# A change to a kernel

A Trainium2 kernel in Tile. Each change is traced through the code before it is run; then its result is given, and at the end why.

## The inputs

From the reference program:

~~~python
D_MODEL = 1024
BATCH = 1
SEQ = 256
DEPTH = 2
N_MIXERS = 2
N_HGRN_LAYERS = (DEPTH + 1) // 2
N_DSA_LAYERS = DEPTH // 2
HGRN_EXPAND = 128
HGRN_HEADS = D_MODEL // HGRN_EXPAND
HGRN_DK = HGRN_EXPAND
HGRN_DV = D_MODEL // HGRN_HEADS
HGRN_CHUNK = 32
ATT_HEADS = 16
ATT_HEAD_DIM = D_MODEL // ATT_HEADS
ATT_KV_HEADS = 2
ATT_GROUP = ATT_HEADS // ATT_KV_HEADS
IDX_HEADS = 8
IDX_HEAD_DIM = 64
TOPK_MAX = 256
Q_BLOCK = 128
DSA_SPLITS = (ATT_HEADS * ATT_HEAD_DIM, ATT_KV_HEADS * ATT_HEAD_DIM, ATT_KV_HEADS * ATT_HEAD_DIM,
              IDX_HEADS * IDX_HEAD_DIM, IDX_HEAD_DIM, IDX_HEADS)
DSA_IN_WIDTH = sum(DSA_SPLITS)
REL_BUCKETS = 32
REL_MAX_DIST = 128
D_FF = 2816
CONV_WIDTH = 3
EPS = 1e-6
NEG_BIG = -1e30
TINY = 1e-30
N_EVEN = (DEPTH + 1) // 2
N_ODD = DEPTH // 2
N_NORMS = 6
D_FF_2 = ((8 * D_MODEL // 3 + 127) // 128) * 128
FFN_RES = 0.5
SB_HEADS = 8
SB_HEAD_DIM = 64
SB_WIDTH = SB_HEADS * SB_HEAD_DIM
SB_BLOCK = 128
CONV_CH = D_MODEL // 2
def setup_inputs(seed=0):
    out = dict(first_inputs(seed))
    for name, value in second_inputs(seed + 1).items():
        if name != "x":
            out[name + "_2"] = value
    return out
def setup_inputs(seed=0):
    import zlib
    import numpy as np
    out = dict(_drawn_inputs(seed))
    spreads = {}
    factors = {'gla_b_gate_2': 8.0}
    for name, (base, spread) in spreads.items():
        noise = np.random.default_rng([zlib.crc32(name.encode()), seed]).standard_normal(out[name].shape)
        drawn = base * np.exp(spread * noise) if base else spread * noise
        out[name] = __import__('jax').numpy.asarray(drawn.astype(out[name].dtype))
    for name, factor in factors.items():
        out[name] = (out[name] * factor).astype(out[name].dtype)
    return out
~~~

## The kernel

This version passes the check below. Parts that the changes do not touch are left out, as marked.

~~~python
from contextlib import ExitStack
import numpy as np
import concourse.bass as bass
import concourse.tile as tile
from concourse import mybir
from concourse._compat import with_exitstack
F32 = mybir.dt.float32
F32R = mybir.dt.float32r
I32 = mybir.dt.int32
AF = mybir.ActivationFunctionType
OP = mybir.AluOpType
AX = mybir.AxisListType
PSUM = bass.MemoryType.PSUM
D = 1024
T = 256
NK = D // 128
DFF = 2816
NF = DFF // 128
EPS = 1e-6
TINY = 1e-30
NEG = -1e30
# ... lines 22 to 27 stand in the diff
    off = 0
    for name, n in (
        ("attn_norm", 16), ("ffn_norm", 16), ("final_norm", 8), ("norm_g_2", 96),
        ("hgrn_gate_norm", 1), ("hgrn_lower_bounds", 8),
        ("ffn_conv_w", 264), ("ffn_conv_b", 88),
        ("conv_dw_w_2", 124), ("conv_dw_b_2", 4), ("conv_ln_g_2", 4), ("conv_ln_b_2", 4),
        ("gla_b_gate_2", 4), ("gla_norm_g_2", 2),
    ):
        PARAMS[name] = (off, n)
        off += n
    return off
NPAR = _param_cols()
class Weights:
    def __init__(self, nc, ctx, tc, chunks, raw_bufs=3, bufs=4, ahead=3):
        self.nc = nc
        self.chunks = chunks
        self.raw_pool = ctx.enter_context(tc.tile_pool(name="wraw", bufs=raw_bufs))
        self.pool = ctx.enter_context(tc.tile_pool(name="wsplit", bufs=bufs))
        self.raw_bufs = raw_bufs
        self.ahead = ahead
        self.raw = {}
        self.out = {}
        self.n_raw = 0
        self.pieces = []
        self.open = None
        self.pool_cols = 0
        self.n_split = 0
        self.pos = 0
    def _load(self):
        if self.n_raw < len(self.chunks):
            c = self.n_raw
            t = self.raw_pool.tile([128, CW], F32, tag="raw", name=f"raw{c}")
            self.nc.sync.dma_start(t[:, :self.chunks[c].shape[-1]], self.chunks[c])
            self.raw[c] = t
            self.n_raw += 1
    def _queue(self):
        c = self.n_split
        if c >= len(self.chunks):
            return
        self.n_split += 1
        while self.n_raw <= c:
            self._load()
        hi = self.pool.tile([128, CW], F32R, tag="whi", name=f"whi{c}")
        lo = self.pool.tile([128, CW], F32R, tag="wlo", name=f"wlo{c}")
        self.out[c] = (hi, lo)
        for i in range(2):
            self.pieces.append((c, i))
    def _low(self):
# ... lines 76 to 80 left out
        raw = self.raw[c]
# ... lines 82 to 89 left out
        if i == 1:
            self.raw.pop(c)
            self._load()
    def piece(self):
# ... lines 94 to 96 left out
        c, i = self.pieces.pop(0)
# ... lines 98 to 101 left out
    def flush(self, low=False):
        while self.pieces:
# ... lines 104 to 106 left out
    def catch_up(self):
        while self.pieces and self.pieces[0][0] <= self.pos + 1:
# ... lines 109 to 112 left out
            t = self.raw[c] = self.raw_pool.tile([128, CW], F32, tag="raw", name=f"raw{c}")
# ... lines 114 to 117 left out
    def get(self):
        c = self.pos
        self.pos += 1
        while self.n_split <= c:
            self._queue()
        while self.pieces and self.pieces[0][0] <= c:
# ... lines 124 to 127 left out
        return self.out.pop(c)
@with_exitstack
def kernel_body(ctx: ExitStack, tc: tile.TileContext, a: dict, out: bass.AP, stop=None, dbg=None):
# ... lines 131 to 139 left out
    def add(name, *idx):
# ... lines 141 to 143 left out
        for c in range(w.shape[0]):
            chunks.append(w[c])
# ... lines 146 to 171 left out
    for _ in start:
# ... lines 173 to 182 left out
    class Stat:
        def __init__(self):
            self.n = 0
        def add(self, src, last=False, scale=1.0):
# ... lines 187 to 190 left out
            else:
                sq = sm.tile([128, T], F32, tag="sq", name="sq", bufs=3)
                S.activation(sq, src, AF.Square, scale=scale)
                if last:
                    self.parts.append(sq)
# ... lines 196 to 207 left out
        def sums(self):
            pss = [axp.tile([128, 512], F32, tag="ax", name="ps_st") for _ in range(2)]
# ... lines 210 to 279 left out
    def split_x(kb, gain):
        S.activation(xh[:, kb], hT[:, kb], AF.Copy, scale=gain[:, kb:kb + 1])
        V.scalar_tensor_tensor(xl[:, kb], hT[:, kb], gain[:, kb:kb + 1], xh[:, kb].bitcast(F32), OP.mult, OP.subtract)
# ... lines 283 to 286 left out
    def mm_tile():
        i = lent.pop(0)
        lent.append(i)
        return mmp[i].tile([128, 2, T], F32, tag="mm", name="mm")
    def run_b(nch, nk, mh, ml, evac, sides=(), single=False, first=None, tiles=16, last=False, lead=False, lag=False):
        ps = None
        behind = []
        def work(b, ps):
            g = evac(b, ps[:, 0]) if single else evac(b - 1, ps)
            if lag:
                next(g)
                for _ in range(2):
# ... lines 299 to 301 left out
                behind.append(g)
            else:
                for _ in g:
                    W.piece()
        c0 = 0
        if first or lead:
# ... lines 308 to 312 left out
            if first and first.begun:
                w, t, joined = first.begun
                later.append([3, joined])
                ws, pss, b0 = [w], [t], 1
            while len(ws) < c0:
                ws.append(W.get())
            while 2 * len(pss) < nb:
                pss.append(mm_tile())
# ... lines 321 to 336 left out
            for i, t in enumerate(pss):
                b = 2 * i + (not single)
                later.append([(1 if early else 3) + i, lambda b=b, t=t: work(b, t)])
        for c in range(c0, nch):
# ... lines 341 to 355 left out
            if not lag or c < nch - 1:
                W.flush()
        if lag:
            drain(behind)
            W.flush()
    def run_o(oh, ol, after, sides=(), gain=None):
        pss = [mm_tile() for _ in range(4)]
        for c in range(4):
# ... lines 364 to 368 left out
            if c == 2 or kk and gain is None:
                W.pool_cols = 512
                W.flush(low=True)
            for j in range(16):
# ... lines 373 to 376 left out
                PE.matmul(o, hi[:, w], oh[kk][:, k], start=kk == 0 and k == 0 and b % 2 == 0, stop=False)
                PE.matmul(o, hi[:, w], ol[kk][:, k], start=False, stop=False)
                PE.matmul(o, lo[:, w], oh[kk][:, k], start=False, stop=kk == 1 and k == 3 and b % 2 == 1)
                if k == 3:
                    step(sides)
                    if not kk and gain is not None:
                        split_x(b, gain)
                    if kk and b % 2:
                        for _ in evac(b - 1, pss[b // 2]):
# ... lines 386 to 396 left out
    def run_a(nch, evac, sides=()):
        for c in range(nch):
            hi, lo = W.get()
            ps = mm_tile()
            for tt in range(2):
# ... lines 402 to 410 left out
                if tt == 1:
                    for _ in evac(c, ps):
# ... lines 413 to 419 left out
    def drain(sides):
        while sides:
            step(sides)
    def staggered(gens):
        live = []
        gens = list(gens)
        while gens or live:
            if gens:
                live.append(gens.pop(0))
# ... lines 429 to 432 left out
    def alternate(gens):
        gens = list(gens)
        while gens:
            g = gens.pop(0)
            if next(g, "end") != "end":
                gens.append(g)
# ... lines 439 to 443 left out
    def after_plain(gain, pool):
        stat = Stat()
        def evac(b, ps):
# ... lines 447 to 450 left out
            for i, _ in bs:
                split_x(i, gain)
            for i, _ in bs:
# ... lines 454 to 456 left out
    def new_x(gain, buf, update, update_g, begun):
        stat = Stat()
        def hi(b):
            for i in (b, b + 1):
                S.activation(xh[:, i], hT[:, i], AF.Copy, scale=gain[:, i:i + 1])
        def lo(b):
            for i in (b, b + 1):
                V.scalar_tensor_tensor(xl[:, i], hT[:, i], gain[:, i:i + 1], xh[:, i].bitcast(F32), OP.mult, OP.subtract)
        def lo_g(b):
            hg = sm.tile([128, 2, T], F32, tag="hg2", name="hg", bufs=1)
            for i in (b, b + 1):
                S.activation(hg[:, i - b], hT[:, i], AF.Copy, scale=gain[:, i:i + 1])
# ... lines 469 to 483 left out
    def after_norm(post, gain, pool, split=True):
        stat = Stat()
        fg = pool.tile([128, NK, T], F32, name="fg")
        if gain is not None:
# ... lines 488 to 490 left out
            V.tensor_tensor(pg, post, gain, OP.mult)
        rest = []
        def parts(bs):
            if gain is not None:
# ... lines 495 to 498 left out
        def evac(b, ps):
# ... lines 500 to 504 left out
            if gain is not None:
# ... lines 506 to 509 left out
            else:
                rest.append(lambda: parts(bs))
            yield
            if gain is not None and split:
                for i in ((0, 1), (2,), (3,), (4,), (5,), (6,), (7,), ())[b]:
                    split_x(i, gain)
        def finish():
            if gain is not None:
# ... lines 518 to 538 left out
            def update(b, e=V, r=rp, n=2):
                for c in range(b, b + 2, n):
# ... lines 541 to 544 left out
                    if gain is None:
                        nc.sync.dma_start(out[:, s], hT[:, s])
            if gain is None:
# ... lines 548 to 556 left out
            return new_x(gain, fg, lambda b: update(b, n=1 if b == 0 else 2), lambda b: update(b, G, rb), (w, psa, joined))
        return evac, finish
    def after_final(norm, gain, pool):
        stat, stat2 = Stat(), Stat()
        ng = sm.tile([128, NK], F32, tag="pg", name="pg", bufs=2)
        V.tensor_tensor(ng, norm, gain, OP.mult)
# ... lines 563 to 570 left out
        return evac, lambda: FinalScale(stat, stat2, norm)
    def ffn(r, after, conv=None):
        with tc.tile_pool(name="ffn", bufs=1, reuse_waits="tile") as fp, ExitStack() as up:
            ft = up.enter_context(tc.tile_pool(name="fft", bufs=2, reuse_waits="tile"))
            hh = fp.tile([128, NF, T], F32R, name="hh")
            hl = fp.tile([128, NF, T], F32R, name="hl")
            if conv is not None:
                us = [ft.tile([128, 2, T + 2], F32, name=f"u{i}", bufs=1) for i in range(3)]
                for u in us:
                    G.memset(u[:, :, 0:2], 0.0)
            def evac_conv(b, ps):
                j = b // 2
                u = us[j % 3]
                def w(i, k):
                    return pcol("ffn_conv_w", (conv * 3 + k) * 2 * NF + i * NF + j)
                V.tensor_tensor(u[:, :, 2:], ps, bc(r.rb, 2), OP.mult)
                for i in range(2):
                    S.activation(ps[:, i], u[:, i, 2:], AF.Identity, bias=pcol("ffn_conv_b", conv * 2 * NF + i * NF + j), scale=w(i, 2))
                yield
                y = ft.tile([128, 2, T], F32, tag="y", name="y")
                for i in range(2):
                    V.scalar_tensor_tensor(ps[:, i], u[:, i, 1:T + 1], w(i, 1), ps[:, i], OP.mult, OP.add)
                for i in range(2):
                    V.scalar_tensor_tensor(y[:, i], u[:, i, 0:T], w(i, 0), ps[:, i], OP.mult, OP.add)
                yield
                s = ft.tile([128, T], F32, tag="s", name="s")
                S.activation(s, y[:, 0], AF.Silu)
                G.tensor_tensor(s, s, y[:, 1], OP.mult)
                split2(hh[:, j], hl[:, j], s, G)
            def evac_glu(b, ps):
                j = b // 2
                u = ft.tile([128, 2, T], F32, tag="y", name="y")
                V.tensor_tensor(u, ps, bc(r.rb, 2), OP.mult)
                yield
                s = ft.tile([128, T], F32, tag="s", name="s")
                S.activation(s, u[:, 0], AF.Silu)
                G.tensor_tensor(s, s, u[:, 1], OP.mult)
                yield
                split2(hh[:, j], hl[:, j], s, G)
            W.pool_cols = 0
            run_b(22, NK, xh, xl, evac_glu if conv is None else evac_conv, first=r, lag=conv is not None)
            up.close()
            W.pool_cols = 0
            evac, finish = after(fp)
            run_b(11, NF, hh, hl, evac, single=True, last=True)
            return finish()
# ... lines 617 to 622 stand in the diff
                for tt in range(2):
                    c = slice(tt * 128, (tt + 1) * 128)
                    PE.matmul(ps[:, ((h - g) * 2 + tt) * 128:][:, :128], KE[:, h, c], QE[:, h, c], start=True, stop=True)
            for h in (g, g + 1):
                V.tensor_tensor(AT[:, h, 0:256].rearrange("p (a t) -> p a t", a=2),
                                ps[:, (h - g) * 256:][:, :256].rearrange("p (a t) -> p a t", a=2), bc(ident, 2), OP.mult)
        V.tensor_tensor(QE, QE, Ft, OP.mult)
        yield
        for li, m in enumerate(LEVELS):
            nb = 128 // m
            ps = axp.tile([128, 512], F32, tag="ax", name="ps_lv")
            for h in range(nh):
                for tt in range(2):
                    q = QE[:, h, tt * 128:(tt + 1) * 128].rearrange("p (b e m) -> p b e m", e=2, m=m)[:, :, 1]
                    PE.matmul(ps[:, (h * 2 + tt) * 64:][:, :64].rearrange("p (b m) -> p b m", m=m),
                              KE[:, h, tt * 128:(tt + 1) * 128], q, start=True, stop=True)
            q4 = QE.rearrange("p h (b e m) -> p (h b) e m", e=2, m=m)
            k4 = KE.rearrange("p h (b e m) -> p (h b) e m", e=2, m=m)
            f4 = Ft.rearrange("p h (b e m) -> p (h b) e m", e=2, m=m)
            fe = f4[:, :, 0, m - 1:m]
            fo = f4[:, :, 1, m - 1:m]
            G.tensor_tensor(k4[:, :, 0], k4[:, :, 0], fo.to_broadcast([128, nh * nb, m]), OP.mult)
            V.tensor_tensor(q4[:, :, 1], q4[:, :, 1], fe.to_broadcast([128, nh * nb, m]), OP.mult)
            if m < 64:
                G.tensor_tensor(fo, fo, fe, OP.mult)
            mk = lmask[:, li * 128:(li + 1) * 128].rearrange("p (b m) -> p b m", m=m)
            dst = AT[:, :, 0:256].rearrange("p h (b e m) -> p h b e m", e=2, m=m)[:, :, :, 1]
            src = ps[:, :nh * 128].rearrange("p (h b m) -> p h b m", h=nh, m=m)
            for h in range(nh):
                V.copy_predicated(dst[:, h], mk, src[:, h])
            yield
        ps = axp.tile([128, 512], F32, tag="ax", name="ps_x")
        for h in range(nh):
# ... lines 656 to 667 stand in the diff
            c = i * 2 * dv
            PE.matmul(ps[:, c:c + dv], at[:, 0:128], I[:, 0, vs], start=True, stop=True)
            PE.matmul(ps[:, c + dv:c + 2 * dv], at[:, 256:384], I[:, 0, vs], start=True, stop=False)
            PE.matmul(ps[:, c + dv:c + 2 * dv], at[:, 128:256], I[:, 1, vs], start=False, stop=True)
        S.activation(o.rearrange("p a v -> p (a v)"), ps, AF.Copy)
        for k in range(w):
            sq = pool.tile([128, dv], F32, tag="osq", name="osq", bufs=2)
            S.activation(sq, o[:, k], AF.Square, accum_out=ss[:, k:k + 1])
        yield
        y = rstd([ss], w, dv)
# ... lines 678 to 698 stand in the diff
            for tt in range(2):
                S.activation(dst[:, tt, c * 256:(c + 1) * 256], ps[:, tt], AF.Copy, scale=r.y[:, tt:tt + 1])
                yield
        return evac
    def evac_scaled(dst, r, b0=0):
        def evac(b, ps):
            V.tensor_tensor(dst[:, b + b0:b + b0 + 2], ps, bc(r.rb, 2), OP.mult)
            yield
        return evac
    def hgrn(r, after):
        W.pool_cols = POOL['hgrn']
        with ExitStack() as ctx2:
            p = ctx2.enter_context(tc.tile_pool(name="hg", bufs=1, reuse_waits="tile"))
            lmask = p.tile([128, 7 * 128], I32, name="lmask")
            nc.scalar.dma_start(lmask, a["lmask"])
            lb = p.tile([128, 8], F32, name="lb")
            lbm = p.tile([128, 8], F32, name="lbm")
            e = p.tile([128, 8], F32, name="lbe")
            s = pcol("hgrn_lower_bounds", 0, 8)
            V.tensor_tensor(e, s, s, OP.subtract)
            S.activation(lb, e, AF.Exp)
            V.reciprocal(lbm, lb)
            V.tensor_tensor(e, lb, lbm, OP.mult)
            V.tensor_tensor(lb, e, e, OP.subtract)
            V.tensor_scalar(lbm, lb, -1.0, 1.0, OP.mult, OP.add)
            I = p.tile([128, 2, D], F32, name="I")
            Gt = p.tile([128, 8, T], F32, name="Gt")
            AT = [p.tile([128, 4, 384], F32, name=f"AT{i}") for i in range(2)]
            Ft, Q, K = [None] * 2, [None] * 2, [None] * 2
            lv = [ctx2.enter_context(ExitStack()) for _ in range(2)]
            for i in (1, 0):
                lp = lv[i].enter_context(tc.tile_pool(name=f"hgl{i}", bufs=1, reuse_waits="tile"))
                Ft[i], Q[i], K[i] = (lp.tile([128, 4, T], F32, name=f"{n}{i}") for n in "FQK")
            def evac_f(b, ps):
                t = p.tile([128, 2, T], F32, tag="ft", name="ft", bufs=2)
                V.tensor_tensor(t, ps, bc(r.rb, 2), OP.mult)
                yield
                f, k, c = Ft[b // 4], K[b // 4], b % 4
                S.activation(f[:, c:c + 2], t, AF.Sigmoid)
                S.activation(k[:, c:c + 2], t, AF.Sigmoid, scale=-1.0)
                for i in range(2):
                    m, l = lbm[:, b + i:b + i + 1], lb[:, b + i:b + i + 1]
                    V.tensor_scalar(f[:, c + i], f[:, c + i], m, l, OP.mult, OP.add)
                    V.tensor_scalar(k[:, c + i], k[:, c + i], m, None, OP.mult)
                V.tensor_scalar(f[:, c:c + 2], f[:, c:c + 2], TINY, None, OP.max)
            def evac_q(b, ps):
                V.tensor_tensor(Q[b // 4][:, b % 4:b % 4 + 2], ps, bc(r.rb, 2), OP.mult)
                done.append(b)
                yield
            def evac_g(b, ps):
                t = p.tile([128, 2, T], F32, tag="ft", name="ft", bufs=2)
                V.tensor_tensor(t, ps, bc(r.rb, 2), OP.mult)
                yield
                S.activation(Gt[:, b:b + 2], t, AF.Silu)
                done.append(b + 10)
            done = []
            oh, ol = [None] * 2, [None] * 2
            def half(i):
                yield from decay_levels(Ft[i], Q[i], K[i], 4, lmask, AT[i], lambda: 4 * i + 2 in done)
                if i == 0:
                    lv[0].close()
                    pool.append(ctx2.enter_context(tc.tile_pool(name="hgo", bufs=1, reuse_waits="tile")))
                while not pool or 8 not in done:
                    yield
                po = pool[0]
                oh[i] = po.tile([128, 4, T], F32R, name=f"oh{i}")
                ol[i] = po.tile([128, 4, T], F32R, name=f"ol{i}")
                us = []
# ... lines 767 to 773 stand in the diff
            sides = [half(0), half(1)]
            run_b(2, NK, xh, xl, evac_f, first=r)
            run_b(2, NK, xh, xl, evac_q)
            run_b(2, NK, xh, xl, lambda b, ps: evac_f(b + 4, ps), sides=sides)
            run_b(2, NK, xh, xl, lambda b, ps: evac_q(b + 4, ps), sides=sides)
            run_a(4, evac_tok(I, r), sides)
            done.append(8)
            run_b(4, NK, xh, xl, evac_g, sides=sides)
            while 20 not in done:
                step(sides)
            return run_o(oh, ol, lambda: after(pool[0]), sides)
    def dsa(r, after):
        W.pool_cols = POOL['dsa']
        with tc.tile_pool(name="ds", bufs=1, reuse_waits="tile") as p, \
                tc.tile_pool(name="dsd", bufs=1, space=bass.MemoryType.DRAM) as dp:
            cm = p.tile([128, 384], F32, name="cm")
            nc.scalar.dma_start(cm, a["dsa_mask"])
            bm = p.tile([128, 16, 384], F32, name="bm")
            qT = p.tile([128, 8, T], F32, name="qT")
            kw = p.tile([128, 2, T], F32, name="kw")
            ksw = p.tile([128, 2, T], F32, name="ksw")
            vt = p.tile([128, 2, 128], F32, name="vt")
            wi = p.tile([128, 2, 8], F32, name="wi")
            oh = [p.tile([128, 4, T], F32R, name=f"oh{i}") for i in range(2)]
            ol = [p.tile([128, 4, T], F32R, name=f"ol{i}") for i in range(2)]
            ch = ExitStack()
            cq = ch.enter_context(tc.tile_pool(name="dsc", bufs=1, reuse_waits="tile"))
            qi = cq.tile([128, 4, T], F32, name="qi")
            rel = cq.tile([32, 32], F32, name="rel")
            onehot = cq.tile([128, 512], F32, tag="rl", name="onehot", bufs=2)[0:32]
            nc.scalar.dma_start(rel, a["rel_bias"])
            nc.scalar.dma_start(onehot, a["onehot"])
            def evac_kw(b, ps):
                V.tensor_tensor(kw[:, 0], ps[:, 0], r.rb, OP.mult)
                V.tensor_tensor(kw[:, 1, ::-1], ps[:, 1], r.rb, OP.mult)
                yield
                nc.scalar.dma_start(ksw[64:128, 0], kw[0:64, 0])
                nc.scalar.dma_start(ksw[0:64, 1], kw[64:128, 1])
                nc.scalar.dma_start(ksw[64:128, 1], kw[0:64, 1])
                ps = axp.tile([128, 512], F32, tag="ax", name="ps_wi")
                for tt in range(2):
                    PE.matmul(ps[:, tt * 8:(tt + 1) * 8], kw[:, 0, tt * 128:(tt + 1) * 128], ident[:, 64:72], start=True, stop=True)
                V.tensor_scalar(wi.rearrange("p a b -> p (a b)"), ps[:, 0:16], float(8 ** -0.5 * 64 ** -0.5), None, OP.mult)
            def evac_v(b, ps):
                vT = p.tile([128, T], F32, name="vT")
                V.tensor_tensor(vT[:, ::-1], ps, r.rb, OP.mult)
# ... lines 820 to 824 left out
            def evac_q(b, ps):
                V.tensor_tensor(qT[:, b:b + 2], ps, bc(r.rb, 2), OP.mult)
                ready.append(b // 2)
                yield
            def choose():
                sc = p.tile([128, 384], F32, name="sc")
                for tt, h0, nh in ((0, 0, 8), (1, 0, 4), (1, 4, 4)):
                    n = (tt + 1) * 128
                    dst = sc[:, tt * 128:tt * 128 + n]
                    pss = [axp.tile([128, 512], F32, tag="ax", name="ps_ix") for _ in range(2)]
# ... lines 835 to 864 left out
            def heads(p):
                st = {}
                def logits(u):
                    pss = [axp.tile([128, 512], F32, tag="ax", name="ps_lg") for _ in range(2)]
# ... lines 869 to 879 left out
                    for tt in range(2):
                        V.tensor_reduce(mx[:, tt], L[:, :, tt * 128:(tt * 2 + 1) * 128], AX.X, OP.max, negate=True)
                def exps(u):
                    s = st["sum", u] = p.tile([128, 2, 2], F32, tag="sum", name="sum", bufs=3)
                    for tt in range(2):
                        for e in range(2):
                            x = st["L", u][:, e, tt * 128:(tt * 2 + 1) * 128]
                            S.activation(x, x, AF.Exp, bias=st["mx", u][:, tt, e:e + 1], accum_out=s[:, tt, e:e + 1])
                def turn(u):
                    s, L = st["sum", u], st["L", u]
                    V.reciprocal(s, s)
                    dg = p.tile([128, 2, 2, 128], F32, tag="dg", name="dg", bufs=2)
                    for tt in range(2):
                        for e in range(2):
                            V.tensor_scalar(dg[:, tt, e], ident, s[:, tt, e:e + 1], None, OP.mult)
                    ps = axp.tile([128, 512], F32, tag="ax", name="ps_pt")
                    ps2 = axp.tile([128, 512], F32, tag="ax", name="ps_pt")
                    for c in range(3):
                        for e in range(2):
                            o = ps[:, (2 * c + e) * 128:][:, :128] if c < 2 else ps2[:, e * 128:][:, :128]
                            PE.matmul(o, L[:, e, c * 128:(c + 1) * 128], dg[:, min(c, 1), e], start=True, stop=True)
                    st["pt", u] = ps, ps2
                def turned(u):
                    PT = st["PT", u] = p.tile([128, 3, 2, 128], F32, tag="PT", name="PT", bufs=2)
                    ps, ps2 = st["pt", u]
                    S.activation(PT[:, 0:2].rearrange("p c e s -> p (c e s)"), ps, AF.Copy)
                    S.activation(PT[:, 2].rearrange("p e s -> p (e s)"), ps2[:, :256], AF.Copy)
                def values(u):
                    PT = st["PT", u]
                    ps = axp.tile([128, 512], F32, tag="ax", name="ps_pv")
                    d = slice(u // 4 * 64, u // 4 * 64 + 64)
                    for e in range(2):
                        o = ps[e * 64:e * 64 + 64]
                        PE.matmul(o[:, 0:128], vt[:, 1, d], PT[:, 0, e], start=True, stop=True)
                        PE.matmul(o[:, 128:256], vt[:, 0, d], PT[:, 1, e], start=True, stop=False)
                        PE.matmul(o[:, 128:256], vt[:, 1, d], PT[:, 2, e], start=False, stop=True)
                    split2(oh[u // 4][:, u % 4], ol[u // 4][:, u % 4], ps[:, :T])
                    done.append(u)
                for n in range(11):
                    while n < 8 and n // 2 not in ready:
                        yield
                    for f, d in ((logits, 0), (turn, 2), (exps, 1), (turned, 2), (biased, 0), (values, 3)):
                        if 0 <= n - d < 8:
                            f(n - d)
                    yield
# ... lines 925 to 931 stand in the diff
            done = []
            run_b(1, NK, xh, xl, evac_kw, first=r)
            run_b(2, NK, xh, xl, evac_scaled(qi, r))
            ps = axp.tile([128, 512], F32, tag="ax", name="ps_rb")
            PE.matmul(ps[0:32, :], rel, onehot, start=True, stop=True)
            bv = cq.tile([128, 512], F32, tag="rl", name="bv", bufs=2)[0:32]
            S.activation(bv, ps[0:32, :], AF.Copy)
            bd = dp.tile([32, 512], F32, name="bd")
            nc.scalar.dma_start(bd, bv)
            for lo, n in ((0, 128), (128, 256)):
                src = bass.AP(tensor=bd.tensor, offset=bd.offset, ap=[[1, 128], [512, 16], [1, n]])
                nc.scalar.dma_start(bm[:, :, lo:lo + n], src)
            sides = [core()]
            run_b(1, NK, xh, xl, evac_v, single=True, tiles=8, sides=sides)
            run_b(4, NK, xh, xl, evac_q, sides=sides)
            while 3 not in done:
                step(sides)
            return run_o(oh, ol, lambda: after(p), sides)
    def hyb(r, after, gain):
        W.pool_cols = POOL['hyb']
        with ExitStack() as ctx2:
            po = ctx2.enter_context(tc.tile_pool(name="hyo", bufs=1, reuse_waits="tile"))
            oh = [po.tile([128, 4, T], F32R, name=f"oh{i}") for i in range(2)]
            ol = [po.tile([128, 4, T], F32R, name=f"ol{i}") for i in range(2)]
            parts = ctx2.enter_context(ExitStack())
            p = parts.enter_context(tc.tile_pool(name="hy", bufs=1, reuse_waits="tile"))
            tri = p.tile([128, 128], F32, name="tri")
            nc.scalar.dma_start(tri, a["tri"])
            sbm = p.tile([128, 384], F32, name="sbm")
            nc.scalar.dma_start(sbm, a["sb_mask"])
            PAD = 30
            c = p.tile([128, 4, T + PAD], F32, name="c")
            G.memset(c[:, :, 0:PAD], 0.0)
            qT = p.tile([128, 4, T], F32, name="qT")
            kT = p.tile([128, 4, T], F32, name="kT")
            vt = p.tile([128, 2, 512], F32, name="vt")
            cv = p.tile([128, 4, T], F32, name="cv")
            cg = p.tile([128, 4, T], F32, name="cg")
            def evac_u(b, ps):
                t = p.tile([128, 2, T], F32, tag="ut", name="ut", bufs=2)
                V.tensor_tensor(t, ps, bc(r.rb, 2), OP.mult)
                yield
                S.activation(t[:, 1], t[:, 1], AF.Sigmoid)
                G.tensor_tensor(c[:, b // 2, PAD:], t[:, 0], t[:, 1], OP.mult)
                conv_ready.append(b // 2)
            NP, SN = (14, 14, 14, 14), (11, 11, 11, 11)
            def dw():
                pv = []
                def tap_v(j, k):
                    w = pcol("conv_dw_w_2", k * 4 + j)
                    x = c[:, j, k:k + T]
                    if k == NP[j]:
                        V.tensor_scalar(pv[j % 2][:, j // 2], x, w, pcol("conv_dw_b_2", j), OP.mult, OP.add)
                    else:
                        V.scalar_tensor_tensor(pv[j % 2][:, j // 2], x, w, pv[j % 2][:, j // 2], OP.mult, OP.add)
                def tap_g(j, k):
                    w = pcol("conv_dw_w_2", k * 4 + j)
                    x = c[:, j, k:k + T]
                    if k == 0:
                        S.activation(cg[:, j], x, AF.Copy, scale=w)
                    else:
                        t = p.tile([128, T], F32, tag="tp", name="tp", bufs=4)
                        S.activation(t, x, AF.Copy, scale=w)
                        G.tensor_tensor(cg[:, j], cg[:, j], t, OP.add)
                for jj in (0, 2):
                    while jj + 1 not in conv_ready:
                        yield
                    dv = [(j, k) for k in range(NP[jj], 31) for j in (jj, jj + 1)]
                    gv = [(j, k) for k in range(NP[jj]) for j in (jj, jj + 1)]
                    if not pv:
                        lent.remove(1)
                        pv.extend(mmp[1].tile([128, 2, T], F32, tag="mm", name="cv") for _ in range(2))
                    n = SN[jj]
                    while dv or gv:
                        for _ in range(-(-len(dv) // n)):
                            tap_v(*dv.pop(0))
                        for _ in range(-(-len(gv) // n)):
                            tap_g(*gv.pop(0))
                        n -= 1
                        yield
# ... lines 1012 to 1017 stand in the diff
                V.tensor_tensor(s, s, cv[:, 3], OP.add)
                while 3 not in done:
                    yield
                ps = axp.tile([128, 512], F32, tag="ax", name="ps_mu")
                PE.matmul(ps[:, :T], ones, s, start=True, stop=True)
                stat = Stat()
                for j in range(4):
                    V.scalar_tensor_tensor(cv[:, j], ps[:, :T], -1.0 / 512, cv[:, j], OP.mult, OP.add)
                    stat.add(cv[:, j], last=j == 3)
                yield
                stat.finish(512)
                yield
                rc = spread_copy(spread(stat.dg))
                V.tensor_tensor(cv, cv, bc(rc, 4), OP.mult)
                for j in range(4):
                    S.activation(cv[:, j], cv[:, j], AF.Silu, bias=pcol("conv_ln_b_2", j), scale=pcol("conv_ln_g_2", j))
                split2(oh[1], ol[1], cv)
                yield
            def heads():
                z, e, q, o = {}, {}, {}, {}
                def scores(h):
                    c = slice(h % 2 * 64, h % 2 * 64 + 64)
                    q[h] = ps = axp.tile([128, 512], F32, tag="ax", name="ps_z")
                    PE.matmul(ps[:, 0:256], kT[c, h // 2, 0:128], qT[c, h // 2], start=True, stop=True)
                    PE.matmul(ps[:, 256:384], kT[c, h // 2, 128:256], qT[c, h // 2, 128:256], start=True, stop=True)
                def masked(h):
                    z[h] = p.tile([128, 384], F32, tag="z", name="z", bufs=5)
                    e[h] = p.tile([128, 384], F32, tag="e", name="e", bufs=3)
                    V.scalar_tensor_tensor(z[h], q.pop(h)[:, :384], 0.125, sbm, OP.mult, OP.add)
                def log1p(h):
                    S.activation(e[h], z[h], AF.Abs)
                    S.activation(e[h], e[h], AF.Exp, scale=-1.0)
                    S.activation(e[h], e[h], AF.Ln, bias=1.0)
                def softplus(h):
                    V.scalar_tensor_tensor(e[h], z[h], 0.0, e[h], OP.max, OP.add)
                def suffix(h):
                    L = e.pop(h)
                    q[h] = ps = axp.tile([128, 512], F32, tag="ax", name="ps_sf")
                    PE.matmul(ps[:, 0:256], tri, L[:, 0:256], start=True, stop=False)
                    PE.matmul(ps[:, 128:256], ones, L[:, 256:384], start=False, stop=True)
                    PE.matmul(ps[:, 256:384], tri, L[:, 256:384], start=True, stop=True)
                def rest(h):
                    V.tensor_tensor(z[h], z[h], q.pop(h)[:, :384], OP.subtract)
                def exp(h):
                    S.activation(z[h], z[h], AF.Exp)
                def values(h):
                    if h % 2 == 0:
                        o[0] = axp.tile([128, 512], F32, tag="ax", name="ps_sv")
                    w = z.pop(h)
# ... lines 1067 to 1070 left out
                def split(h):
                    if h % 2:
                        split2(oh[0][:, h // 2], ol[0][:, h // 2], o[0][:, :T])
                        done.append(h // 2)
                for n in range(12):
                    while n < 8 and n // 2 not in ready:
# ... lines 1077 to 1090 left out
            ready, done, conv_ready = [], [], []
# ... lines 1092 to 1094 left out
            sides.insert(0, heads())
            W.pool_cols = 256
            run_b(4, NK, xh, xl, evac_kq, sides=sides)
            while 3 not in done or 1 not in lent:
# ... lines 1099 to 1102 left out
            return run_o(oh, ol, behind, sides, gain)
    def gla(r, after, gain):
        W.pool_cols = POOL['gla']
        with ExitStack() as ctx2:
            po = ctx2.enter_context(tc.tile_pool(name="glp", bufs=1, reuse_waits="tile"))
            oh = [po.tile([128, 4, T], F32R, name=f"oh{i}") for i in range(2)]
            ol = [po.tile([128, 4, T], F32R, name=f"ol{i}") for i in range(2)]
# ... lines 1110 to 1113 left out
            I = p.tile([128, 2, D], F32, name="I")
            Gt = p.tile([128, 8, T], F32, name="Gt")
# ... lines 1116 to 1124 left out
            def evac_g(b, ps):
                V.tensor_tensor(glr, ps, r.rb, OP.mult)
                done.append(40)
                yield
            def gates():
                while 40 not in done:
                    yield
                pss = [axp.tile([128, 512], F32, tag="ax", name="ps_g") for _ in range(2)]
                for j in range(4):
                    PE.matmul(pss[j // 2][:, j % 2 * T:(j % 2 + 1) * T], wg[:, j * 128:(j + 1) * 128], glr[0:32], start=True, stop=True)
                S.preload_act_table_set("natural_log_exp_and_others")
                z = [lp.tile([128, 2 * T], F32, name=f"gz{i}") for i in range(2)]
                e = [lp.tile([128, 2 * T], F32, name=f"ge{i}") for i in range(2)]
                for j in range(4):
                    c = slice(j % 2 * T, (j % 2 + 1) * T)
                    S.activation(z[j // 2][:, c], pss[j // 2][:, c], AF.Identity, bias=pcol("gla_b_gate_2", j))
                yield
                for i in range(2):
                    V.scalar_tensor_tensor(e[i], z[i], -1.0, z[i], OP.mult, OP.min)
                for i in range(2):
                    S.activation(e[i], e[i], AF.Exp)
                    S.activation(e[i], e[i], AF.Ln, bias=1.0)
                yield
                for i in range(2):
                    V.scalar_tensor_tensor(z[i], z[i], 0.0, e[i], OP.min, OP.subtract)
                    S.activation(Ft[i].rearrange("p a b -> p (a b)"), z[i], AF.Exp, scale=1.0 / 16)
                yield
                done.append(41)
                gp.close()
                pool.append(parts.enter_context(tc.tile_pool(name="glo", bufs=1, reuse_waits="tile")))
            def evac_qk(b, ps):
                i = b // 4
                if b % 4 == 0:
                    V.tensor_tensor(K[i], ps, bc(r.rb, 2), OP.mult)
                else:
                    V.scalar_tensor_tensor(Q[i], ps, float(128 ** -0.5), bc(r.rb, 2), OP.mult, OP.mult)
                    done.append(i)
                yield
            def evac_r(b, ps):
                t = p.tile([128, 2, T], F32, tag="rt", name="rt", bufs=1)
                V.tensor_tensor(t, ps, bc(r.rb, 2), OP.mult)
                yield
                S.activation(Gt[:, b:b + 2], t, AF.Silu)
                done.append(b + 10)
            done = []
            pool = []
            def half(i):
                yield from decay_levels(Ft[i], Q[i], K[i], 2, lmask, AT[i], lambda: i in done and 41 in done)
                while 8 not in done:
                    yield
                us = []
# ... lines 1176 to 1182 stand in the diff
            sides = [gates(), half(0), half(1)]
            run_b(4, NK, xh, xl, evac_qk, sides=sides, lead=True)
            run_a(4, evac_tok(I, r), sides)
            done.append(8)
            run_b(4, NK, xh, xl, evac_r, sides=sides)
            while 20 not in done:
                step(sides)
            def behind():
                parts.close()
                return after(ctx2.enter_context(tc.tile_pool(name="glf", bufs=1, reuse_waits="tile")), split=False)
            return run_o(oh, ol, behind, sides, gain)
    gain = pcol("attn_norm", 0, 8)
    W.piece()
    W._low()
    for b in range(NK):
        split_x(b, gain)
    W.flush(low=True)
    W._queue()
    W.flush(low=True)
    stat = Stat()
    for b in range(NK):
        stat.add(hT[:, b], last=b == NK - 1)
    W._queue()
    W.flush(low=True)
    V.tensor_copy(g2, pcol("norm_g_2", 0, 96))
    for l in range(2):
        for i in (1, 5):
            V.tensor_scalar(post_gain(l, i), post_gain(l, i), 0.5, None, OP.mult)
    r = Scale(stat, by_block=True)
    ng = [[pcol("norm_g_2", (l * 6 + i) * 8, 8) for i in range(6)] for l in range(2)]
    def plain(gain):
        return lambda p: after_plain(gain, p)
    def final(norm, gain):
        return lambda p: after_final(norm, gain, p)
    def normed(l, i, gain):
        return lambda p, split=True: after_norm(post_gain(l, i), gain, p, split)
    phases = [
        lambda r: hgrn(r, plain(pcol("ffn_norm", 0, 8))),
        lambda r: ffn(r, plain(pcol("attn_norm", 8, 8)), conv=0),
        lambda r: dsa(r, plain(pcol("ffn_norm", 8, 8))),
        lambda r: ffn(r, final(pcol("final_norm", 0, 8), ng[0][0]), conv=1),
        lambda r: ffn(r, normed(0, 1, ng[0][2])),
        lambda r: hyb(r, normed(0, 3, ng[0][4]), ng[0][4]),
        lambda r: ffn(r, normed(0, 5, ng[1][0])),
        lambda r: ffn(r, normed(1, 1, ng[1][2])),
# ... lines 1228 to 1326 left out
~~~

## The check

Each version is built for the chip and then run in the instruction-level simulator with its race detector on. The run must end, and the outputs must be finite and agree with the reference within bounds. A version can fail by a data race, a semaphore race, a deadlock, NaN or inf, wrong values, a read of memory that it has not written, or a refusal by the build. The simulator fills memory that was never written with NaN and refuses most reads of bytes that still belong to an earlier tile. Tile gives a tile its slot at its first write; tiles of one tag take their slots in the order in which the code first writes them, while other ready work may be reordered; a deadlock over slots is found when the kernel is built.

## Change 1, to the kernel above

~~~diff
--- before.py
+++ after.py
@@ -22,6 +22,10 @@
 MARK = -3e38
 CW = 2048
 POOL = dict(hgrn=0, dsa=0, hyb=0, gla=0)
+MEANLAG = 3
+HL = (1, 3)
+GL = (1, 1)
+LVL = 0
 LEVELS = (1, 2, 4, 8, 16, 32, 64)
 PARAMS = {}
 def _param_cols():
@@ -617,6 +621,8 @@
     def decay_levels(Ft, QE, KE, nh, lmask, AT, ready):
         while not ready():
             yield
+        for _ in range(LVL):
+            yield
         for g in range(0, nh, 2):
             ps = axp.tile([128, 512], F32, tag="ax", name="ps_dg")
             for h in (g, g + 1):
@@ -656,12 +662,16 @@
             PE.matmul(ps[:, h * 128:(h + 1) * 128], KE[:, h, 0:128], QE[:, h, 128:256], start=True, stop=True)
         S.activation(AT[:, :, 256:384], ps[:, :nh * 128].rearrange("p (h t) -> p h t", h=nh), AF.Copy)
         yield
-    def decay_out(pool, heads, dv, I, gain, Gt, oh, ol, gated):
+    busy = []
+    def decay_out(pool, heads, dv, I, gain, Gt, oh, ol, gated, lag):
+        while not gated() or len(busy) == 2:
+            yield
+        busy.append(1)
         nv = dv // 128
         n = len(heads)
         w = 2 * n
         o = pool.tile([128, w, dv], F32, tag="o", name="o", bufs=2)
-        ss = pool.tile([128, w], F32, tag="ss", name="ss", bufs=3)
+        ss = pool.tile([128, w], F32, tag="ss", name="ss", bufs=4)
         ps = axp.tile([128, 512], F32, tag="ax", name="ps_o")
         for i, (h, at) in enumerate(heads):
             vs = slice(h * dv, (h + 1) * dv)
@@ -678,21 +688,21 @@
         dg = pool.tile([128, w, 128], F32, tag="odg", name="odg", bufs=2)
         for k in range(w):
             V.tensor_scalar(dg[:, k], ident, y[:, k:k + 1], None, OP.mult)
-        yield
+        for _ in range(lag):
+            yield
         ps = axp.tile([128, 512], F32, tag="ax", name="ps_ot")
         for i in range(n):
             for v in range(nv):
                 for tt in range(2):
                     c = (i * nv + v) * T + tt * 128
                     PE.matmul(ps[:, c:c + 128], o[:, 2 * i + tt, v * 128:(v + 1) * 128], dg[:, 2 * i + tt], start=True, stop=True)
-        while not gated():
-            yield
         xo = pool.tile([128, 2, T], F32, tag="xo", name="xo", bufs=2)
         b0 = heads[0][0] * nv
         for i in range(2):
             v = i % nv
             V.scalar_tensor_tensor(xo[:, i], ps[:, i * T:(i + 1) * T], gain[:, v:v + 1], Gt[:, b0 + i], OP.mult, OP.mult)
         split2(oh, ol, xo)
+        busy.pop()
         yield
     def evac_tok(dst, r):
         def evac(c, ps):
@@ -767,7 +777,7 @@
                 for u in (0, 2):
                     hs = [(4 * i + h, AT[i][:, h]) for h in (u, u + 1)]
                     us.append(decay_out(po, hs, 128, I, pcol("hgrn_gate_norm"), Gt, oh[i][:, u:u + 2], ol[i][:, u:u + 2],
-                                        lambda b=4 * i + u: b + 10 in done))
+                                        lambda b=4 * i + u: b + 10 in done, HL[i]))
                 yield from staggered(us)
                 done.append(20 + i)
             pool = []
@@ -925,7 +935,6 @@
             def core():
                 yield from choose()
                 ch.close()
-                yield
                 with tc.tile_pool(name="dsh", bufs=1, reuse_waits="tile") as hp:
                     yield from heads(hp)
             ready = []
@@ -1012,6 +1021,8 @@
                     for j in (jj, jj + 1):
                         V.tensor_tensor(cv[:, j], pv[j % 2][:, j // 2], cg[:, j], OP.add)
                 lent.append(1)
+                for _ in range(MEANLAG):
+                    yield
                 s = p.tile([128, T], F32, name="cs")
                 V.tensor_tensor(s, cv[:, 0], cv[:, 1], OP.add)
                 V.tensor_tensor(s, s, cv[:, 2], OP.add)
@@ -1176,7 +1187,7 @@
                 for u in range(2):
                     h = 2 * i + u
                     us.append(decay_out(pool[0], [(h, AT[i][:, u])], 256, I, pcol("gla_norm_g_2", 0, 2), Gt,
-                                        oh[i][:, 2 * u:2 * u + 2], ol[i][:, 2 * u:2 * u + 2], lambda h=h: 2 * h + 10 in done))
+                                        oh[i][:, 2 * u:2 * u + 2], ol[i][:, 2 * u:2 * u + 2], lambda h=h: 2 * h + 10 in done, GL[i]))
                 yield from staggered(us)
                 done.append(20 + i)
             run_b(1, NK, xh, xl, evac_g, single=True, tiles=8, first=r)
~~~

### Trace

1. The hunks in order.
 - Constants: `MEANLAG = 3`, `HL = (1, 3)`, `GL = (1, 1)`, `LVL = 0`. No memory.
 - `decay_levels`: a loop of `LVL` yields after `ready()`.
 - `decay_out` entry: `busy` list, the gate moved to the front, a parameter `lag`, tag `ss` from 3 to 4 buffers; touches the order of first writes of `o`, `ss`, `odg`, `xo` and the PSUM tag `ax`.
 - `decay_out` middle: one yield becomes `lag` yields, the old gate goes, `busy.pop()` is added.
 - `hgrn`: passes `HL[i]`.
 - `dsa` `core`: one yield between `ch.close()` and pool `dsh` goes.
 - `hyb` `dw`: three yields between `lent.append(1)` and tile `cs`.
 - `gla`: passes `GL[i]`.

2. Names. `lambda b=4 * i + u: b + 10 in done, HL[i]` sits in a call, and a lambda body ends at the comma, so `HL[i]` is the tenth argument. `decay_out(pool, heads, dv, I, gain, Gt, oh, ol, gated, lag)` has ten parameters. `HL[i]` is evaluated while `half(i)` runs. The `gla` call has `GL[i]` in the same place. `busy` is only mutated, never assigned, inside `decay_out`, so the closure finds the list.

3. `LVL` is 0, so `for _ in range(LVL)` gives no yield. The level code emits as before.

4. Can the new gate spin for ever at trace time? In `hgrn` the gates are 10 and 12 for half 0, 14 and 16 for half 1. `evac_g` does `done.append(b + 10)` for b = 0, 2, 4, 6, giving 10, 12, 14, 16. In `gla`, h = 0..3 gives 2h + 10 = 10, 12, 14, 16, and `evac_r` appends the same. None of those evacuations waits for a `decay_out`; they only need projections. The gates all open.

5. Can `busy` lock? A unit appends once it has left the loop, and no yield lies between the test and `busy.append(1)`, so the count never exceeds 2. After that come only `yield`, `for _ in range(lag): yield` and `busy.pop()`; no conditional loop remains inside the held region. Trip: units A, B of half 0 enter, busy = 2; C of half 1 spins; A emits `split2`, pops, busy = 1; C enters. The last unit pops to 0. The order of arrival does not matter, since no holder waits on a spinner. `gla` finds an empty list provided every `hgrn` unit finished, which its output projection needs anyway.

6. Slots, by hand. `o` has 2 buffers, first written by `S.activation(o..., ps, AF.Copy)` and last read by the `ps_ot` matmuls. With at most two units in flight, the third `o` is written only after some unit has emitted its last read. Is that the unit whose slot comes next? If B popped before A (lags 1 and 3 across halves allow it: A from half 1, B from half 0), the new write may want A's slot while A's matmuls are not yet emitted. Units in flight from both halves: half 0's second unit (lag 1) enters after half 1's first (lag 3) only if gate 12 opens after gate 14. `evac_g` opens 12 before 14, but half 0 units might be stepped late.

7. Following that question. A unit of half 1 enters only when 14 is in `done`. 12 is there already by then, as `run_b` evacuates blocks in order. Half 0's units were created earlier, or half 0 sits ahead in `sides = [half(0), half(1)]`; `half(1)` also needs `4 * i + 2` = 6 from a later projection. So half 0's pair has normally entered before any half 1 unit, and half 1 gets in as half 0 pops. Within a half both units have one lag and `staggered` starts them in order, so they leave in order. With A0, A1 of lag 1 and then B0, B1 of lag 3, entry and exit orders agree. Even an exchange would be a matter of a free slot: the third tile is first written while one of two buffers has been released, and the allocator takes from a free pool. The order of steps across sides is in left-out `step`; the printed order points to no crossing. In `gla` both lags are 1.

8. The other tags. `odg` and `xo` have 2 buffers; `odg` spans the lag, and two units fit. `xo` is written and consumed with no yield between. `ss` has 4 buffers for two live units, more than needed; at 16 bytes of content per partition the growth is too small to sum. The tag list inside `rstd` is left out, but `y` is read by the `dg` scaling, before the lag.

9. PSUM. `ps_o` is allocated, filled and copied with no yield. `ps_ot` formerly stayed open over the gate; now matmuls and `V.scalar_tensor_tensor(xo[:, i], ps...` follow without a yield, so an `ax` bank is held for less time. In the `hgrn` form each of `ps_ot`'s four 128-column regions is one `start=True, stop=True` matmul, no partial sum remains open. The `ps_o` group for head i issues `at[:, 256:384]` with start, then `at[:, 128:256]` with stop directly after; a start in the same bank clears bits between heads only after that stop, so the clear that the Trainium skill's PSUM page describes loses no sum.

10. Is `Gt` written before its read? The gate stands before `o`, and `S.activation(Gt[:, b:b + 2], t, AF.Silu)` is emitted before `done.append(b + 10)`. The moved gate is stricter than the old position. `AT` and `I` live in pools that outlast the units: `half` reaches the units after `8 not in done`, and only after `decay_levels`.

11. `core`: without the yield, pool `dsh` opens straight after `ch.close()`. Readers of `qi` are in `choose`, finished; `rel`, `onehot`, `bv` were used before `sides = [core()]`. So no access to `dsc` is emitted after the close. `logits` may now come a step earlier, but `n // 2 not in ready` still guards `qT`. `values(0)` needs n = 3, hence `ready` 1, later than the `evac_v` run that fills `vt`. Reused bytes get Tile's waits.

12. `dw`: after `lent.append(1)` the `cv` sums from `pv` are already emitted, so a new `mm` tile in `mmp[1]` has all earlier readers on record. `cs` is first written three steps later; it reads only `cv`, and the gate `while 3 not in done` is unchanged.

13. Do the extra yields make `run_o` read `oh[1]` too early? `while 3 not in done or 1 not in lent` can end with `dw` at its first MEANLAG yield. Left: two more yields, the stat step, the finish step, then the split step, five resumptions. `run_o` calls `step(sides)` when k is 3, four times per chunk and eight times before chunk 2. Whether each call resumes all sides stands in the left-out `step`, and whether chunk 2 drains them in left-out lines 364 to 368. Five is inside eight. In `hgrn` a lag 3 unit of half 1 needs perhaps seven to nine after half 0 ends; the passing kernel likewise entered `run_o` with only 20 in `done`, so a drain there is plausible but unseen.

14. Weighing: no fault follows from printed lines. The riskiest new access is the first write of `o` by the third unit under mixed lags, closed by `len(busy) == 2` together with the pop after the last read. The remaining doubt is the unseen drain before `oh[1]` is read. The forecast is a pass.

Verdict before the run: it passes the check (chance of passing: 84 in 100).

### Result

The version passed the check.

## Why change 1 passed

A near version deadlocked:

~~~text
DeadlockException: Deadlock detected!
Tile raw18_1503 (needed by I-1504, InstDMACopy from kernel.py::64) is waiting for a slot of tag 'raw' of pool 'wraw' (bufs=3); all of that tag's slots are held by raw15_1125, raw16_1215, raw17_1321.
Tile o_1381 (needed by I-1390, InstActivation from kernel.py::678) is waiting for a slot of tag 'o' (without tag= or offset=, a tile's tag is its name) of pool 'hgo' (bufs=2); all of that tag's slots are held by o_1276, o_1344.
If the tiles on a line above must be live at the same time, raise bufs= for their tag or give some of them another tag.
  line 1330, in kernel: with _tile.TileContext(nc) as tc:
~~~

From that version to this one:

~~~diff
--- before.py
+++ after.py
@@ -663,10 +663,14 @@
         S.activation(AT[:, :, 256:384], ps[:, :nh * 128].rearrange("p (h t) -> p h t", h=nh), AF.Copy)
         yield
+    busy = []
     def decay_out(pool, heads, dv, I, gain, Gt, oh, ol, gated, lag):
+        while not gated() or len(busy) == 2:
+            yield
+        busy.append(1)
         nv = dv // 128
         n = len(heads)
         w = 2 * n
         o = pool.tile([128, w, dv], F32, tag="o", name="o", bufs=2)
-        ss = pool.tile([128, w], F32, tag="ss", name="ss", bufs=3)
+        ss = pool.tile([128, w], F32, tag="ss", name="ss", bufs=4)
         ps = axp.tile([128, 512], F32, tag="ax", name="ps_o")
         for i, (h, at) in enumerate(heads):
@@ -687,6 +691,4 @@
         for _ in range(lag):
             yield
-        while not gated():
-            yield
         ps = axp.tile([128, 512], F32, tag="ax", name="ps_ot")
         for i in range(n):
@@ -701,4 +703,5 @@
             V.scalar_tensor_tensor(xo[:, i], ps[:, i * T:(i + 1) * T], gain[:, v:v + 1], Gt[:, b0 + i], OP.mult, OP.mult)
         split2(oh, ol, xo)
+        busy.pop()
         yield
     def evac_tok(dst, r):
~~~

The weak place is tag `o` of pool `hgo`, with `bufs=2` for four `hgrn` units. A unit first writes `o` in `S.activation(o.rearrange(...), ps, AF.Copy)`, and its last readers are the `ps_ot` matmuls.

In the near version `while not gated(): yield` stood between them. A unit whose gate was shut kept its `o`, and nothing stopped a third unit from writing another. The message shows `o_1381`, needed by the activation I-1390, finding both slots held by `o_1276` and `o_1344`. At the same time `raw18_1503` waits for raw slots held by `raw15_1125`, `raw16_1215` and `raw17_1321`. Likely the write of `o_1381` stands in the code before the reads that would free a slot, and the weight splitting is stuck behind it. The message does not name that edge, nor which half owns each `o`.

Now `while not gated() or len(busy) == 2` stands before `o`, and `busy.pop()` after its last read. A third unit's write therefore follows a complete earlier unit in the code. A safe rule, from the code and the message: when a tile of a tag is first written, fewer earlier tiles of that tag than it has slots may still have reads or writes to come in the code, those of the writing instruction itself included. The kernel before the change had its gate after the `ps_ot` matmuls, so a shut gate held no unread `o`.

On a chip. No chip run of this version is shown, and a pass in the simulator leaves that open.

The trace in hindsight. The forecast was right. Steps 5 to 7 decided it: at most two units hold an `o`, no conditional wait lies inside the held stretch, and the pop follows the last read. The counts recompute: gates 10, 12, 14, 16; four `ps_ot` regions of 128 columns; 16 bytes of `ss` content in `hgrn`; five resumptions in step 13. Steps 7 and 13 rested on the left-out `step` and on left-out lines of `run_o`, and the "seven to nine" resumptions were a guess. The pass settles the doubt whether `oh[1]` is ready in time, for the simulator only. The trace did not say that the gate's old place, after the `ps_ot` matmuls, kept a shut gate from holding an unread `o`.

To carry over. When a generator's wait is moved relative to a tile's first write and last read, count how many generators can hold that tile's tag while waiting, and compare with its `bufs`.
